# A change to a kernel

A Trainium2 kernel in raw Bass. Each change is traced through the code before it is run; then its result is given, and at the end why.

## The inputs

From the reference program:

~~~python
D_MODEL = 1024
BATCH = 1
SEQ = 256
DEPTH = 1
D_MIX = D_MODEL
ATTN_WIDTH = D_MIX // 2
HGRN_WIDTH = D_MIX - ATTN_WIDTH
ATTN_HEAD_DIM = 64
N_Q_HEADS = ATTN_WIDTH // ATTN_HEAD_DIM
N_KV_HEADS = 2
KV_WIDTH = N_KV_HEADS * ATTN_HEAD_DIM
WINDOW = 128
ATTN_BLOCK = 128
HGRN_HEAD_DIM = 128
N_HGRN_HEADS = HGRN_WIDTH // HGRN_HEAD_DIM
HGRN_CHUNK = 64
N_EXPERTS = 32
TOP_K = 4
D_EXPERT = D_MODEL
SWIGLU_LIMIT = 7.0
SWIGLU_ALPHA = 1.702
LN_EPS = 1e-5
RMS_EPS = 1e-6
DEEPNORM_ALPHA = (2.0 * DEPTH) ** 0.25
DEEPNORM_BETA = (8.0 * DEPTH) ** -0.25
IN_WIDTHS = (ATTN_WIDTH, KV_WIDTH, KV_WIDTH, HGRN_WIDTH, HGRN_WIDTH, HGRN_WIDTH, HGRN_WIDTH, HGRN_WIDTH)
IN_COLS = sum(IN_WIDTHS)
IN_SPLITS = tuple(int(c) for c in np.cumsum(IN_WIDTHS)[:-1])
kernel_name = 'hymba_swa_hgrn2_moe_encoder'
_drawn_inputs = setup_inputs
def setup_inputs(seed: int = 0) -> dict:
    key = jax.random.key(seed)
    ks = jax.random.split(key, 20)
    f32 = jnp.float32
    nrm = lambda k, shape, sc: jax.random.normal(k, shape, f32) * sc
    col_scale = jnp.concatenate([
        jnp.full((w,), sc, f32) for w, sc in zip(
            IN_WIDTHS, (1.0, 1.0, DEEPNORM_BETA, 1.0, DEEPNORM_BETA, 1.0, 1.0, 1.0))])
    return {
        'x': nrm(ks[0], (BATCH, SEQ, D_MODEL), 1.0),
        'emb_ln_g': 1.0 + nrm(ks[1], (D_MODEL,), 0.02),
        'emb_ln_b': nrm(ks[2], (D_MODEL,), 0.02),
        'w_in': nrm(ks[3], (DEPTH, D_MODEL, IN_COLS), D_MODEL ** -0.5) * col_scale,
        'attn_sink': nrm(ks[4], (DEPTH, N_Q_HEADS), 0.5),
        'hgrn_lb_logits': nrm(ks[5], (2, DEPTH + 1, HGRN_WIDTH), 0.1),
        'hgrn_norm_g': 1.0 + nrm(ks[6], (DEPTH, HGRN_WIDTH), 0.02),
        'w_out': nrm(ks[7], (DEPTH, D_MIX, D_MODEL), D_MIX ** -0.5 * DEEPNORM_BETA),
        'ln1_g': 1.0 + nrm(ks[8], (DEPTH, D_MODEL), 0.02),
        'ln1_b': nrm(ks[9], (DEPTH, D_MODEL), 0.02),
        'w_router': nrm(ks[10], (DEPTH, D_MODEL, N_EXPERTS), D_MODEL ** -0.5),
        'b_router': nrm(ks[11], (DEPTH, N_EXPERTS), 0.01),
        'w_up': nrm(ks[12], (DEPTH, N_EXPERTS, D_MODEL, 2 * D_EXPERT), D_MODEL ** -0.5),
        'b_up': nrm(ks[13], (DEPTH, N_EXPERTS, 2 * D_EXPERT), 0.01),
        'w_down': nrm(ks[14], (DEPTH, N_EXPERTS, D_EXPERT, D_MODEL), D_EXPERT ** -0.5 * DEEPNORM_BETA),
        'b_down': nrm(ks[15], (DEPTH, N_EXPERTS, D_MODEL), 0.01),
        'ln2_g': 1.0 + nrm(ks[16], (DEPTH, D_MODEL), 0.02),
        'ln2_b': nrm(ks[17], (DEPTH, D_MODEL), 0.02),
    }
def setup_inputs(seed=0):
    import zlib
    import numpy as np
    out = dict(_drawn_inputs(seed))
    spreads = {}
    factors = {'attn_sink': 4.59,
     'hgrn_norm_g': 4.64,
     'b_router': 2.935,
     'b_up': 8.0,
     'b_down': 8.0,
     'ln2_g': 2.864,
     'ln2_b': 2.874}
    for name, (base, spread) in spreads.items():
        noise = np.random.default_rng([zlib.crc32(name.encode()), seed]).standard_normal(out[name].shape)
        drawn = base * np.exp(spread * noise) if base else spread * noise
        out[name] = __import__('jax').numpy.asarray(drawn.astype(out[name].dtype))
    for name, factor in factors.items():
        out[name] = (out[name] * factor).astype(out[name].dtype)
    return out
~~~

## The kernel

This version passes the check below. Parts that the changes do not touch are left out, as marked.

~~~python
from contextlib import ExitStack
import concourse.bass as bass
from concourse import mybir
F32 = mybir.dt.float32
F32R = mybir.dt.float32r
BF16 = mybir.dt.bfloat16
I32 = mybir.dt.int32
U32 = mybir.dt.uint32
ALU = mybir.AluOpType
ACT = mybir.ActivationFunctionType
AX_X = mybir.AxisListType.X
P = 128
TOPK = 4
WINDOW = 128
HG_CHUNK = 64
# ... lines 16 to 21 left out
def counted(eng, sem):
    state = {"n": 0}
    def tick(ins):
        state["n"] += 1
        ins.then_inc(sem, 1)
    def settle():
        eng.wait_ge(sem, state["n"])
    def link(ins):
        tick(ins)
        settle()
    return link, tick, settle, state
def encoder_layer(nc, x, emb_ln_g, emb_ln_b, w_in, attn_sink, hgrn_lb_logits, hgrn_norm_g, w_out,
                  ln1_g, ln1_b, w_router, b_router, w_up, b_up, w_down, b_down, ln2_g, ln2_b, out):
    D = x.shape[2]
    KT = D // P
    TT = x.shape[1] // P
    TOK = TT * P
    NE = w_router.shape[2]
    FF = w_down.shape[2]
    HQ = attn_sink.shape[1]
    DH, NG = 64, 2
    QPG = HQ // NG
    HW = hgrn_norm_g.shape[1]
    NH = HW // P
    NC = TOK // HG_CHUNK
# ... lines 47 to 50 left out
    CW = 4 * FF
# ... lines 52 to 58 left out
    SPLIT = range(1, 7)
    with ExitStack() as ctx:
        def sb(name, shape, dt=F32):
            return ctx.enter_context(nc.sbuf_tensor(name, shape, dt))
        def sem(name):
            return ctx.enter_context(nc.semaphore(name))
        bank = [ctx.enter_context(nc.psum_tensor(f"bank{i}", [P, 512], F32)) for i in range(8)]
        BUFS = 11
# ... lines 67 to 73 stand in the diff
                nc.sbuf_tensor("wbuf", [P, 2, CW], F32) as wbuf, \
                nc.sbuf_tensor("tail_mem", [P, 2 * CW], F32) as tail_mem, \
                nc.sbuf_tensor("late", [P, CW], F32) as late:
# ... lines 77 to 79 left out
        halves = ring[:, :, :].rearrange("p c (a n) -> p (c a) n", a=2)
        hT = late[:, 0:KT * TOK].rearrange("p (k n) -> p k n", k=KT)
# ... lines 82 to 90 stand in the diff
        state3 = halves[:, 3, 0:1024].rearrange("p (d n) -> p d n", d=2)
        scanm = wide(7)
# ... lines 93 to 95 left out
        actT = bench[:, 1024:1536]
        bias = actT
# ... lines 98 to 104 stand in the diff
        glu, lin, sig = (bench[:, o:o + 512] for o in (1536, 3072, 3584))
        act_ = sig
# ... lines 107 to 116 left out
        def w_raw(u):
            i = u % WBUF // 2
            return (wbuf[:, i - 1, :] if i else bench)[:, u % 2 * 2048:(u % 2 + 1) * 2048]
# ... lines 120 to 126 stand in the diff
        lncat = tail_mem[:, 4 * NH * TOK:]
# ... lines 128 to 136 stand in the diff
        qaT = mixa[:, 1024:2048].rearrange("p (j n) -> p j n", j=HQ // 2)
        FIXED = NE - 2
# ... lines 139 to 164 left out
        st = sb("st", [P, TT, 2, 6])
        mv = sb("mv", [P, TT, 2])
# ... lines 167 to 173 stand in the diff
        m8 = sb("m8", [P, TT, 8])
        i8 = sb("i8", [P, TT, 8], U32)
# ... lines 176 to 187 left out
        ln1b = (glu, dist[:, :, :].rearrange("p t n -> p (t n)"))
        bsel = sb("bsel", [P, SLOTS], BF16)
        trio = sb("trio", [P, NE])
        putT = sb("putT", [P, TOK])
        names = ("x_in0 x_in1 emb_in rows_in ln1_in ln2_in par_in "
                 "wout_in bias_in braw_in bias_left bup_split bup_in zeroed consts h_ready lb_ps proj_done job_done logf_ready logf_in exps_in "
                 "k_ready var_ready std_ready zg_sig mx_ready prob_ready prob_shared rec_cat rms_std mix_half "
# ... lines 195 to 200 stand in the diff
        win_in = [sem(f"win_in{i}") for i in range(WBUF)]
        proj_read = [sem(f"proj_read{i}") for i in range(len(GROUPS))]
# ... lines 203 to 209 left out
        STEPS = [("hT", 0, 0), ("hT", 0, 1), ("first", 0, 0), ("hT", 1, 0), ("hT", 1, 1), ("first", 0, 1), ("first", 1, 0)]
        STEPS += [("first", 1, 1), ("proj", "qa", 1), ("proj", "kv", 0)] + two_of("zf0") + two("score", 0) + two("score", 1)
        STEPS += two_of("zf1") + two("pT", 0) + two("score", 2)
        STEPS += two_of("qh") + two("pT", 1) + two("score", 3)
        STEPS += [("proj", "ih", 0), ("pv", 0, 0), ("proj", "ih", 1)] + two("pT", 2) + two("kpT", 0)
# ... lines 215 to 222 stand in the diff
        def job_is_done(eng, j):
            eng.wait_ge(s["job_done"], J[j] + 1)
        def job_is_read(eng, j):
            eng.wait_ge(job_read[J[j] % 4], J[j] // 4 + 1)
        def job_bank(j):
            return bank[J[j] % 4]
        def read(ins, j):
            ins.then_inc(job_read[J[j] % 4], 1)
        rank_bank = (bank[1], bank[6])
# ... lines 232 to 240 stand in the diff
            return ap.rearrange("p (h c n) -> p c h n", h=2, c=2)[:, c]
        def pair(name, c):
# ... lines 243 to 246 left out
        w_out_v = w_out[0].rearrange("(k p) n -> p k n", p=P)
# ... lines 248 to 286 left out
        def load_chunk(sp, n):
            sp.dma_start(buffer(n), source(*what(n))).then_inc(chunk_in[n % BUFS], 16)
# ... lines 289 to 297 left out
        def _(sp):
            for t in range(TT):
                sp.dma_start(X[:, t, :], x_v[:, t, :]).then_inc(s[f"x_in{t}"], 16)
            for u, (name, h) in enumerate(UNITS):
                if u == WBUF:
                    for i in range(3):
                        sp.dma_start(braw[i * NE:(i + 1) * NE, :], b_up[0]).then_inc(s["braw_in"], 16)
                if u >= WBUF:
                    sp.wait_ge(s["proj_done"], u - WBUF + 1)
# ... lines 307 to 310 left out
                sp.dma_start(w_raw(u).rearrange("p (k n) -> p k n", k=KT),
                             w_in_v[:, :, c0:c0 + 256]).then_inc(win_in[u % WBUF], 16)
            sp.wait_ge(s["proj_done"], len(UNITS) - 3)
            for g in range(NG):
                sp.dma_start(wbuf[g * DH:(g + 1) * DH, 0, :].rearrange("p (k n) -> p k n", k=QPG),
# ... lines 316 to 348 stand in the diff
            for c in range(2):
                sp.dma_start(bias[c * SLOTS:c * SLOTS + NE, :], b_down[0][:, c * 512:(c + 1) * 512]).then_inc(s["bias_in"], 16)
# ... lines 351 to 383 left out
        def _(pool):
# ... lines 385 to 413 left out
                   allow_small_or_imprecise_dtypes=True))
# ... lines 415 to 420 stand in the diff
        CONSTS, EPS_CONSTS, IDENT_CONSTS = 12, 2, 3
        @block.scalar
        def _(act):
            a = nc.scalar
            link, tick, settle, _ = counted(act, s["act_step"])
# ... lines 426 to 437 left out
            act.wait_ge(s["consts"], EPS_CONSTS)
# ... lines 439 to 453 left out
            def high(u):
                act.wait_ge(win_in[u % WBUF], 16 * (u // WBUF + 1))
                if u - 4 in SPLIT:
                    act.wait_ge(s["proj_done"], u - 4 + 1)
                a.copy(w_high(u), w_raw(u)).then_inc(s["w_high_ready"], 1)
            high(1)
            for i in range(2):
                for t in range(TT):
                    job_is_read(act, ("hT", t, i))
                a.copy(h_high[:, 4 * i:4 * i + 4, :], hT[:, 4 * i:4 * i + 4, :]).then_inc(s["h_high_ready"], 1)
# ... lines 464 to 470 left out
            for i, g in enumerate((ln1_g, ln1_b)):
                act.dma_start(ln1rows[i * KT:(i + 1) * KT, :], g[0].rearrange("(k p) -> k p", p=P)).then_inc(s["ln1rows_in"], 16)
            act.wait_ge(s["lbm_ready"], 1)
            a.activation(lbe[:, :, :, :], lbe[:, :, :, :], ACT.Exp).then_inc(s["lb_exp"], 1)
            def sig_gate(d):
                name = f"zf{d}"
                unit_is_done(act, name)
                tick(a.activation(tiles_of(hg[d]["k"], 0), pair(name, 0), ACT.Sigmoid))
# ... lines 479 to 492 stand in the diff
                    sc = score[b % 2][:, j * TOK:(j + 1) * TOK]
                    tick(a.activation(sc, sc, ACT.Exp, bias=nm[:, b % 2, j:j + 1], scale=DH ** -0.5,
                                      accum_out=den[:, b % 2, j:j + 1]))
                settle()
                a.activation(es[:, b % 2, :], es[:, b % 2, :], ACT.Exp).then_inc(s["prob_ready"], 1)
            def probs_turned(b):
                if b == 2:
                    job_is_done(act, ("pv", 0, 0))
# ... lines 501 to 510 stand in the diff
                    read(a.copy(kpt(d)[:, t, :], job_bank(("kpT", d, t))[:, :]), ("kpT", d, t))
            def sig_out(t):
                unit_is_done(act, "zg")
                a.activation(gz[:, t, :], proj_bank("zg", t)[:, :], ACT.Sigmoid).then_inc(s["zg_sig"], 1)
# ... lines 515 to 520 stand in the diff
            unit_is_done(act, "qa")
            q4 = qaT.rearrange("p j n -> p (j n)")
            tick(a.copy(tiles_of(q4, 0), pair("qa", 0)))
            a.copy(tiles_of(q4, 1), pair("qa", 1)).then_inc(proj_read[GI["qa"]], 1)
# ... lines 525 to 533 left out
            log_gate(1)
            exps(0)
# ... lines 536 to 553 stand in the diff
                for h in range(NH):
                    w = slice(h * P, (h + 1) * P)
                    ins = a.activation(scanm[:, t * HW + h * P:t * HW + (h + 1) * P], job_bank(("o", t, 0))[:, w], ACT.Square,
                                       accum_out=ssq[:, t, h:h + 1])
# ... lines 558 to 567 stand in the diff
            turned("x1T", 1, 0)
            turned("x1T", 1, 1)
# ... lines 570 to 575 left out
            def tokens_out(p, b=0):
                act.wait_ge(s["gath_done"], p + 1)
                a.copy(xg, bank[b][:, :]).then_inc(s["xg_ready"], 1)
# ... lines 579 to 582 left out
            def activated(p):
                for n in range(2):
                    act.wait_ge(s["glu_ready"], 2 * p + n + 1)
                    w = slice(n * 256, n * 256 + 256)
                    a.activation(sig[:, w], glu[:, w], ACT.Sigmoid, scale=SIG_ALPHA).then_inc(s["sig_ready"], 1)
            def summed(used, b=2):
                act.wait_ge(s["chunk_used"], used)
                a.copy(ysb, bank[b][:, :]).then_inc(s["y_ready"], 1)
            def act_turned(p):
                act.wait_ge(s["actT_ps"], p + 1)
                a.copy(actT, bank[3][:, :]).then_inc(s["actT_ready"], 1)
            def gates_turned(p, b=2):
                act.wait_ge(s["put_ps"], p + 2)
                a.copy(putT[:, :], bank[b][:, 0:TOK]).then_inc(s["put_ready"], 1)
# ... lines 597 to 609 left out
            act.wait_ge(s["bias_in"], 32)
            act.sem_inc(s["put_ready"], 1)
            act.sem_inc(s["y_ready"], 1)
# ... lines 613 to 630 left out
        def _(dve):
            v = nc.vector
            link, tick, settle, vstate = counted(dve, s["dve_step"])
# ... lines 634 to 642 left out
            def centred(t):
                dve.wait_ge(s["std_ready"], t + 1)
                link(v.reciprocal(rstd[:, t:t + 1], rstd[:, t:t + 1]))
                v.tensor_scalar(X[:, t, :], X[:, t, :], mv[:, t, 0:1], rstd[:, t:t + 1], ALU.subtract,
                                ALU.mult).then_inc(s["h_ready"], 1)
# ... lines 648 to 650 left out
                    ins = v.tensor_scalar(hT[:, 4 + k, t * P:(t + 1) * P], job_bank(("hT", t, 1))[:, k * P:(k + 1) * P],
                                          embT[:, 0, 4 + k:5 + k], embT[:, 1, 4 + k:5 + k], ALU.mult, ALU.add)
# ... lines 653 to 660 left out
            dve.wait_ge(s["lb_ps"], 1)
# ... lines 662 to 670 left out
            def low(u):
                dve.wait_ge(s["w_high_ready"], u - SPLIT[0] + 1)
                v.tensor_tensor(w_low(u), w_raw(u), w_high(u).bitcast(F32), ALU.subtract).then_inc(s["w_low_ready"], 1)
            low(1)
            for i in range(2):
# ... lines 676 to 679 left out
                v.tensor_tensor(h_low[:, k4, :], hT[:, k4, :], h_high[:, k4, :].bitcast(F32),
                                ALU.subtract).then_inc(s["h_low_ready"], 1)
# ... lines 682 to 686 left out
            v.tensor_tensor(lbe[:, :, :, :], lbt[:, :, :, :],
                            lbs[:, :, :].unsqueeze(2).broadcast_to([P, 2, 2, NH]), ALU.subtract).then_inc(s["lbm_ready"], 1)
            dve.wait_ge(s["consts"], CONSTS)
# ... lines 690 to 710 left out
            dve.sem_inc(proj_read[GI["kv"]], 1)
            low(5)
            low(6)
            def bias_rest(r, n):
                dve.wait_ge(s["bup_split"], 2 * n - 1)
                v.tensor_tensor(braw[r, :], braw[r, :], bsplit16[r, :], ALU.subtract).then_inc(s["bias_left"], 1)
            def cseq(ap):
                return ap.rearrange("p (c n) -> p c n", n=HG_CHUNK)
            def gates(d):
                dve.wait_ge(proj_read[GI[f"zf{d}"]], 1)
                B = hg[d]
                for h in range(NH):
                    w = slice(h * TOK, (h + 1) * TOK)
# ... lines 724 to 741 stand in the diff
                tick(v.tensor_copy(tiles_of(qhT, 1), pair("qh", 1)))
                settle()
# ... lines 744 to 758 stand in the diff
                    job_is_done(dve, ("pT", b - 2, 1))
                for h in range(2):
# ... lines 761 to 779 left out
            def shared(b):
                dve.wait_ge(s["prob_ready"], b + 1)
                link(v.tensor_tensor(den[:, b % 2, :], den[:, b % 2, :], es[:, b % 2, :], ALU.add))
                link(v.reciprocal(rden[:, b % 2, :], den[:, b % 2, :]))
                sc = score[b % 2].rearrange("p (j n) -> p j n", j=QPG)
# ... lines 785 to 790 stand in the diff
                                           (maskF, maskB)[d][:, 0:HG_CHUNK].bitcast(I32).unsqueeze(1).broadcast_to([P, NH, HG_CHUNK]),
                                           job_bank(("aT", d, t))[:, 0:NH * HG_CHUNK].rearrange("p (h n) -> p h n", h=NH)),
                         ("aT", d, t))
            def states(d, i):
                job_is_done(dve, ("kv", d, i))
                ps, c = job_bank(("kv", d, i)), chunk_of(d, i)
                if i == 0:
                    ins = v.tensor_copy(S(d, 0), ps[:, :])
                else:
                    job_is_read(dve, ("kv", d, i - 1))
# ... lines 801 to 807 stand in the diff
                read(ins, ("kv", d, i))
# ... lines 809 to 823 left out
            unit_is_done(dve, "ih")
            tick(v.tensor_copy(ih[:, 0, :], proj_bank("ih", 0)[:, :]))
# ... lines 826 to 831 stand in the diff
            def each(i):
                return lnT[:, i, :].unsqueeze(2).broadcast_to([P, KT, NE])
            job_is_done(dve, ("lnT", 0, 0))
            link(v.tensor_copy(lnT[:, :, :], job_bank(("lnT", 0, 0))[:, 0:2 * KT].rearrange("p (m k) -> p m k", m=2)))
            dve.sem_inc(job_read[J["lnT", 0, 0] % 4], 1)
            dve.wait_ge(s["proj_done"], len(UNITS))
            link(v.tensor_tensor(wtmp, wr[:, :, :], each(1), ALU.mult))
            tick(v.tensor_reduce(gb[:, 1, :], wtmp.rearrange("p k e -> p e k"), AX_X, ALU.add))
# ... lines 840 to 856 stand in the diff
            link(v.tensor_scalar(gmean[:, :], gsum[:, 0:NE], 1.0 / D, None, ALU.mult))
            dve.sem_inc(job_read[J["gsum", 0, 0] % 4], 1)
            v.tensor_tensor(wr[:, :, :], wr[:, :, :], gmean[:, :].unsqueeze(1).broadcast_to([P, KT, NE]),
                            ALU.subtract).then_inc(s["router_in"], 1)
            for t in range(TT):
                dve.wait_ge(s["rms_std"], t + 1)
                link(v.reciprocal(rr[:, t, :], rr[:, t, :]))
                for h in range(NH):
                    tick(v.scalar_tensor_tensor(
                        out=rec[:, t, h * P:(h + 1) * P],
                        in0=job_bank(("o", t, 0))[:, h * P:(h + 1) * P],
                        scalar=rr[:, t, h:h + 1], in1=gz[:, t, h * P:(h + 1) * P], op0=ALU.mult, op1=ALU.mult))
# ... lines 869 to 877 stand in the diff
                there = aside[:, w] if t == 0 else X[:, t, w]
                v.scalar_tensor_tensor(out=there, in0=X[:, t, w], scalar=DEEP_ALPHA, in1=bank[4 + 2 * t + n][:, :],
                                       op0=ALU.mult, op1=ALU.add).then_inc(s["pre_ready"], 1)
# ... lines 881 to 895 left out
            def normed(t, n):
                w = slice(n * 512, n * 512 + 512)
                v.scalar_tensor_tensor(out=X[:, t, w], in0=X[:, t, w], scalar=rstd[:, t:t + 1],
                                       in1=ln1b[n], op0=ALU.mult, op1=ALU.add).then_inc(s["x1_ready"], 1)
            def logits(t):
# ... lines 901 to 908 left out
                v.tensor_reduce(mask[:, t, :], hot[:, 0, t, :, :].rearrange("p j e -> p e j"), AX_X,
                                ALU.add).then_inc(s["mask_ready"], 1)
            def keys(t):
# ... lines 912 to 915 left out
                v.tensor_scalar(key[:, t, :], key[:, t, :], -NOT_HERE, None, ALU.add).then_inc(s["key_ready"], 1)
# ... lines 917 to 919 left out
            dve.wait_ge(s["proj_done"], len(UNITS))
# ... lines 921 to 941 left out
            v.tensor_copy(bsel[:, :], trio[:, 0:1].broadcast_to([P, SLOTS])).then_inc(s["picked"], 1)
# ... lines 943 to 945 left out
            dve.sem_inc(s["top_ready"], 1)
# ... lines 947 to 954 left out
            v.tensor_reduce(gate[:, :, :], hot[:, 1, :, :, :].rearrange("p t j e -> p t e j"), AX_X,
                            ALU.add).then_inc(s["gate_ready"], 1)
# ... lines 957 to 960 left out
            v.tensor_reduce(cnt[:, 4:5], cnt[:, 1:4], AX_X, ALU.add).then_inc(s["ex_ready"], 1)
# ... lines 962 to 992 left out
            def expert_pass(p, here, following, first=False, last=False):
# ... lines 994 to 1011 left out
                for n in range(2):
# ... lines 1013 to 1015 left out
                    v.scalar_tensor_tensor(out=lin[:, w], in0=lin[:, w], scalar=1.0, in1=glu[:, w],
                                           op0=ALU.add, op1=ALU.mult).then_inc(s["dve_step"], 1)
# ... lines 1018 to 1034 left out
            for t in range(TT):
# ... lines 1036 to 1043 left out
                for n in range(2):
                    w = slice(n * 512, n * 512 + 512)
                    v.scalar_tensor_tensor(out=X[:, t, w], in0=X[:, t, w], scalar=rstd[:, t:t + 1],
                                           in1=ln2p[:, 1, w], op0=ALU.mult, op1=ALU.add).then_inc(s["y_normed"], 1)
        @block.tensor
        def _(pe):
            mm = nc.tensor.matmul
            tr = nc.tensor.transpose
            pe.wait_ge(s["consts"], IDENT_CONSTS)
# ... lines 1053 to 1060 left out
            def project(name, half):
# ... lines 1062 to 1074 left out
                def rounded(outs, columns=True):
                    high, low = (x.rearrange("p (k n) -> p k n", k=KT) for x in (w_high(u), w_low(u)))
                    for i, (wp, hp) in enumerate(((high, h_high), (low, h_high), (high, h_low))):
                        if i == 0:
                            pe.wait_ge(s["w_high_ready"], u - SPLIT[0] + 1)
                            pe.wait_ge(s["h_high_ready"], 2)
                        elif i == 1:
                            pe.wait_ge(s["w_low_ready"], u - SPLIT[0] + 1)
# ... lines 1083 to 1103 left out
                ins.then_inc(s["proj_done"], 1)
            def first_unit(t, i):
# ... lines 1106 to 1113 left out
                if (t, i) == (1, 1):
                    ins.then_inc(s["proj_done"], 1)
# ... lines 1116 to 1132 stand in the diff
                    ins.then_inc(s["mix_half"], 1)
            def chunk_rows(c):
                return slice(HG_CHUNK * (c % 2), HG_CHUNK * (c % 2) + HG_CHUNK)
            def recur(o, t):
# ... lines 1137 to 1146 left out
                pe.wait_ge(s["S_ready"], 2)
# ... lines 1148 to 1156 left out
            def scores_of(b):
                t, g = BATCH[b]
                for q in range(2):
                    for i in range(2):
# ... lines 1161 to 1163 left out
                        if q == 1:
                            ins.then_inc(s["job_done"], 1)
            def chunk_states(i):
                for h in range(NH):
                    w = slice(h * P, (h + 1) * P)
                    for d in range(2):
# ... lines 1170 to 1172 left out
                        if h == NH - 1:
                            ins.then_inc(s["job_done"], 1)
            for step in STEPS:
                kind, d, i = step
# ... lines 1177 to 1198 left out
                if kind in ("score", "kv") and J[step] >= 3:
                    pe.wait_ge(job_read[(J[step] + 1) % 4], (J[step] + 1) // 4)
                if J[step] >= 4:
                    pe.wait_ge(job_read[J[step] % 4], J[step] // 4)
                keep_warm(b, WARM.get(step, (0, 0))[0])
                if step == ("hT", 0, 0):
                    pe.wait_ge(s["rows_in"], 48)
                    tr(bank[7][:, 0:32], rows[:, :], ident[0:32, 0:32]).then_inc(s["lb_ps"], 1)
                keep_warm(b, WARM.get(step, (0, 0))[1])
                if kind == "hT":
                    pe.wait_ge(s["h_ready"], d + 1)
# ... lines 1210 to 1214 left out
                elif kind == "catT":
                    pe.wait_ge(s["rec_cat"], d - 1)
# ... lines 1217 to 1318 left out
            def up_weights(p, c):
                if isinstance(p, int):
                    by, count = landed[up_at(p, c)]
# ... lines 1322 to 1325 left out
            def down_weights(p, c, last):
# ... lines 1327 to 1330 left out
                if isinstance(p, int):
                    by, count = landed[down_at(p, c)]
# ... lines 1333 to 1463 left out
    for i, (shape, dtype) in enumerate(_OUTS):
# ... lines 1465 to 1470 left out
~~~

## The check

Each version is built for the chip and then run in the instruction-level simulator with its race detector on. The run must end, and the outputs must be finite and agree with the reference within bounds. A version can fail by a data race, a semaphore race, a deadlock, NaN or inf, wrong values, a read of memory that it has not written, or a refusal by the build. The simulator fills memory that was never written with NaN and refuses most reads of bytes that still belong to an earlier tile.

## Change 1, to the kernel above

~~~diff
--- before.py
+++ after.py
@@ -67,7 +67,8 @@
         with nc.sbuf_tensor("bench_r", [P, 1, CW], F32R) as bench_r, \
                 nc.sbuf_tensor("ring_r", [P, CHUNKS, CW], F32R) as ring_r, \
                 nc.sbuf_tensor("wbuf_r", [P, 2, CW], F32R) as wbuf_r, \
-                nc.sbuf_tensor("tail_r", [P, 2 * CW], F32R) as tail_r:
+                nc.sbuf_tensor("tail_r", [P, 2 * CW], F32R) as tail_r, \
+                nc.sbuf_tensor("late_r", [P, CW], F32R) as late_r:
             pass
         with nc.sbuf_tensor("bench3", [P, 1, CW], F32) as bench3, \
                 nc.sbuf_tensor("ring", [P, CHUNKS, CW], F32) as ring, \
@@ -82,9 +83,7 @@
         half = ring[:, :, :].rearrange("p c (a n) -> p (c a) n", a=4)
         def wide(i):
             return half[:, i, :]
-        hg = [dict(k=wide(8 + d * 4), C=wide(9 + d * 4), qrel=wide(10 + d * 4), krel=wide(11 + d * 4),
-                   A=wide(20 + d * 2), qe=wide(21 + d * 2), Dl=wide(16 + d * 2), kp=wide(17 + d * 2))
-              for d in range(2)]
+        hg = [dict(k=wide(8 + d), qrel=wide(10 + d), qe=wide(12 + d), krel=wide(14 + d), kp=wide(17 + d)) for d in range(2)]
         score = [wide(0), wide(1)]
         probT = [wide(2), wide(3)]
         state = halves[:, 2, :].rearrange("p (d i n) -> p d i n", d=2, i=2)
@@ -98,7 +97,7 @@
         bup = bench[:, 2048:3072]
         bup16 = bup.bitcast(BF16)
         braw = halves[0:3 * NE, 2, :]
-        bsplit = halves[:, 3, 0:1024]
+        bsplit = wide(16)
         bsplit16 = bsplit.bitcast(BF16)
         aside = bench[:, 3072:4096]
         ln1g = bench[:, 512:1536]
@@ -120,7 +119,7 @@
         halves_r = ring_r[:, :, :].rearrange("p c (a n) -> p (c a) n", a=2)
         h_high, h_low = (tail_r[:, o:o + KT * TOK].rearrange("p (k n) -> p k n", k=KT) for o in (2 * NH * TOK, 4 * NH * TOK + 2 * D))
         def w_high(u):
-            return halves_r[:, 6 + (u - SPLIT[0]) % 4, :]
+            return halves_r[:, (10, 11, 8, 9)[(u - SPLIT[0]) % 4], :]
         def w_low(u):
             i = u % WBUF // 2
             return (wbuf_r[:, i - 1, :] if i else bench_r[:, 0, :])[:, u % 2 * 2048:(u % 2 + 1) * 2048]
@@ -128,9 +127,13 @@
         lnp = lncat[:, 0:2 * D].rearrange("p (i n) -> p i n", i=2)
         ln2p = ring[:, 0, 0:2 * D].rearrange("p (i n) -> p i n", i=2)
         kpad = lnp[:, 0, :].rearrange("p (g o n) -> p g o n", g=NG, o=2)
-        attT = lncat[:, 2 * D:3 * D].rearrange("p (k n) -> p k n", n=TOK)
-        rec = lncat[:, 3 * D:4 * D].rearrange("p (t n) -> p t n", t=TT)
         mixa = tail_mem[:, 0:4 * NH * TOK]
+        attT = mixa[:, 1024:2048].rearrange("p (k n) -> p k n", n=TOK)
+        rec = mixa[:, 0:1024].rearrange("p (t n) -> p t n", t=TT)
+        att_low = tail_r[:, 1024:2048].rearrange("p (k n) -> p k n", n=TOK)
+        rec_low = tail_r[:, 2048:3072].rearrange("p (t k n) -> p t k n", t=TT, k=4)
+        cat_high = late_r[:, 0:KT * TOK].rearrange("p (k n) -> p k n", k=KT)
+        out_high = (ring_r[:, 5, :], tail_r[:, CW:2 * CW])
         qhT = mixa[:, 0:1024]
         ih = mixa[:, 3072:4096].rearrange("p (t n) -> p t n", t=TT)
         gz = mixa[:, 2048:3072].rearrange("p (t n) -> p t n", t=TT)
@@ -167,7 +170,7 @@
         rstd = sb("rstd", [P, TT])
         mx = sb("mx", [P, QPG])
         nm, den, es, rden = (sb(n, [P, 2, QPG]) for n in ("nm", "den", "es", "rden"))
-        decay = sb("decay", [P, 2, NH * NC])
+        edge = sb("edge", [P, 2, 3, NH * NC])
         ssq = sb("ssq", [P, TT, NH])
         rr = sb("rr", [P, TT, NH])
         lg = sb("lg", [P, TT, NE])
@@ -195,6 +198,7 @@
                  "mix_done hT_params h_high_ready h_low_ready w_high_ready w_low_ready ln1rows_in gsum_in router_in pre_ready x1_ready logit_done top_ready g4_ready mask_ready gate_ready "
                  "rank_done ex_ready route_done key_ready sel_ready plan_ps plan_ready lbm_ready lb_exp "
                  "kpT_ready aT_ready S_ready chunk_used picked put_ps gath_done xg_ready xT_ps actT_ps "
+                 "out_high_ready out_low_ready att_high_ready att_low_ready rec_high_ready rec_low_ready "
                  "half_in0 half_in1 last_in0 last_in1 scat_done plan_read put_ready xT_ready actT_ready y_ready glu_ready lin_ready sig_ready act_ready "
                  "y_normed stored dve_step act_step pool_step tail_step").split()
         s = {n: sem(n) for n in names}
@@ -215,8 +219,8 @@
         STEPS += [("proj", "zg", 0)] + two("kpT", 1) + two("aT", 0) + two("aT", 1) + [("lnT", 0, 0)] + two("pT", 3)
         STEPS += [("proj", "zg", 1), ("pv", 1, 0), ("kv", 0, 0), ("kv", 1, 0)]
         STEPS += [("kv", 0, 1), ("kv", 1, 1), ("mix", 1, (0, 0)), ("kv", 0, 2), ("kv", 1, 2), ("mix", 1, (0, 1)), ("gsum", 0, 0)]
-        STEPS += [("o", 0, 0), ("mix", 0, (0, 0)), ("mix", 0, (0, 1)), ("catT", 2, 0), ("o", 1, 0)]
-        STEPS += [("mix", 0, (1, 0)), ("catT", 3, 0), ("mix", 0, (1, 1)), ("mix", 1, (1, 0)), ("mix", 1, (1, 1))]
+        STEPS += [("o", 0, 0), ("o", 1, 0), ("mix", 0, (0, 0)), ("catT", 2, 0), ("mix", 0, (0, 1)), ("catT", 3, 0)]
+        STEPS += [("mix", 0, (1, 0)), ("mix", 0, (1, 1)), ("mix", 1, (1, 0)), ("mix", 1, (1, 1))]
         STEPS += two("x1T", 0) + two("x1T", 1) + two("logit", 0) + two("logit", 1)
         jobs = [x for x in STEPS if x[0] not in ("first", "proj", "mix", "logit")]
         J = {j: n for n, j in enumerate(jobs)}
@@ -232,9 +236,9 @@
         def proj_bank(name, i):
             return bank[4 + 2 * (GI[name] % 2) + i]
         def kpt(d):
-            return hg[d]["Dl"].rearrange("p (t n) -> p t n", t=TT)
+            return hg[d]["k"].rearrange("p (t n) -> p t n", t=TT)
         def a_of(d):
-            return hg[d]["A"][:, 0:TT * NH * HG_CHUNK].rearrange("p (t h n) -> p t h n", t=TT, h=NH)
+            return hg[d]["krel"][:, 0:TT * NH * HG_CHUNK].rearrange("p (t h n) -> p t h n", t=TT, h=NH)
         def unit_is_done(eng, name, half=1):
             eng.wait_ge(s["proj_done"], UI[name, half if (name, 1) in UI else 0] + 1)
         def tiles_of(ap, c):
@@ -316,33 +320,30 @@
                              w_out[0][g * QPG * DH:(g + 1) * QPG * DH, :].rearrange("(k p) n -> p k n", p=DH)).then_inc(s["wout_in"], 16)
             sp.wait_ge(s["proj_done"], len(UNITS) - 1)
             sp.dma_start(wbuf[:, 1, :].rearrange("p (k n) -> p k n", k=4), w_out_v[:, 4:8, :]).then_inc(s["wout_in"], 16)
-            job_is_done(sp, ("aT", 1, TT - 1))
-            load_chunk(sp, 2)
             sp.wait_ge(s["bup_split"], 4)
             sp.wait_ge(s["zeroed"], 1)
             sp.dma_start(bup, bsplit).then_inc(s["bup_in"], 16)
-            load_chunk(sp, 3)
             sp.wait_ge(s["proj_done"], len(UNITS))
             sp.wait_ge(s["mx_ready"], len(BATCH))
             sp.dma_start(ln1g, ln1_g[0].partition_broadcast(P)).then_inc(s["ln1_in"], 16)
             for i, half in enumerate(ln1b):
                 sp.dma_start(half, ln1_b[0][i * 512:(i + 1) * 512].partition_broadcast(P)).then_inc(s["ln1_in"], 16)
-            for t in range(TT):
-                job_is_read(sp, ("pv", t, 0))
+            job_is_done(sp, ("pv", 1, 0))
             load_chunk(sp, 0)
             job_is_done(sp, ("kv", 1, NC - 2))
+            load_chunk(sp, 2)
+            sp.wait_ge(s["bup_in"], 16)
             load_chunk(sp, 4)
+            job_is_done(sp, ("o", 1, 0))
+            load_chunk(sp, 3)
+            sp.wait_ge(s["rec_cat"], TT)
+            load_chunk(sp, 1)
             sp.wait_ge(s["mix_half"], TT)
-            load_chunk(sp, 6)
-            sp.wait_ge(s["job_done"], J["o", 1, 0] + 1)
-            load_chunk(sp, 5)
-            sp.wait_ge(s["rec_cat"], TT)
-            for n in (1, 8):
+            for n in (5, 6):
                 load_chunk(sp, n)
-            sp.wait_ge(s["job_done"], J["catT", 3, 0] + 1)
-            load_chunk(sp, 9)
             sp.wait_ge(s["mix_done"], 2 * TT)
-            load_chunk(sp, 7)
+            for n in (7, 8, 9):
+                load_chunk(sp, n)
             sp.wait_ge(s["x1_ready"], 2 * TT)
             load_chunk(sp, 10)
             sp.wait_ge(s["zeroed"], 2)
@@ -415,6 +416,7 @@
             const(g.memset(esel[:, :], 0.0))
             const(g.memset(putT[:, :], 0.0))
             zero, _, _, _ = counted(pool, s["zeroed"])
+            pool.wait_ge(s["proj_done"], 4)
             zero(g.memset(bsplit[3 * NE:P, :], 0.0))
             pool.wait_ge(s["x1_ready"], 2 * TT)
             zero(g.memset(bias, 0.0))
@@ -479,14 +481,13 @@
                 a.activation(tiles_of(hg[d]["k"], 1), pair(name, 1), ACT.Sigmoid).then_inc(proj_read[GI[name]], 1)
             def log_gate(d):
                 act.wait_ge(s["logf_ready"], d + 1)
-                a.activation(hg[d]["C"], hg[d]["qe"], ACT.Ln).then_inc(s["logf_in"], 1)
+                a.activation(hg[d]["krel"], hg[d]["qe"], ACT.Ln).then_inc(s["logf_in"], 1)
             def exps(d):
-                act.wait_ge(s["exps_in"], 2 * d + 1)
-                a.activation(hg[d]["qrel"], hg[d]["A"], ACT.Exp).then_inc(s["k_ready"], 1)
-                a.activation(hg[d]["krel"], hg[d]["A"], ACT.Exp, scale=-1.0).then_inc(s["k_ready"], 1)
-                act.wait_ge(s["exps_in"], 2 * d + 2)
-                a.activation(hg[d]["kp"], hg[d]["Dl"], ACT.Exp).then_inc(s["k_ready"], 1)
-                a.activation(hg[d]["qe"], hg[d]["C"], ACT.Exp).then_inc(s["k_ready"], 1)
+                act.wait_ge(s["exps_in"], d + 1)
+                a.activation(edge[:, d, :, :], edge[:, d, :, :], ACT.Exp).then_inc(s["k_ready"], 1)
+                a.activation(hg[d]["qrel"], hg[d]["krel"], ACT.Exp).then_inc(s["k_ready"], 1)
+                act.wait_ge(s["k_ready"], 3 * d + 2)
+                a.activation(hg[d]["krel"], hg[d]["krel"], ACT.Exp, scale=-1.0).then_inc(s["k_ready"], 1)
             def probs(b):
                 act.wait_ge(s["mx_ready"], b + 1)
                 for j in range(QPG):
@@ -501,10 +502,14 @@
                 for h in range(2):
                     job_is_done(act, ("pT", b, h))
                     read(a.copy(probT[b % 2][:, h * 512:(h + 1) * 512], job_bank(("pT", b, h))[:, :]), ("pT", b, h))
-            def attended(t):
-                job_is_done(act, ("pv", t, 0))
-                read(a.copy(attT[:, :, t * P:(t + 1) * P],
-                            job_bank(("pv", t, 0))[:, :].rearrange("p (k n) -> p k n", k=QPG)), ("pv", t, 0))
+            def turned_to(dst, kind, i):
+                job_is_done(act, (kind, i, 0))
+                return a.copy(dst, job_bank((kind, i, 0))[:, :].rearrange("p (k n) -> p k n", k=4))
+            def out_high_part(half):
+                act.wait_ge(s["wout_in"], (32, 48)[half])
+                for i in range(2):
+                    w = slice(i * CW // 2, (i + 1) * CW // 2)
+                    a.copy(out_high[half][:, w], wbuf[:, half, w]).then_inc(s["out_high_ready"], 1)
             def k_turned(d):
                 job_is_done(act, ("kpT", d, TT - 1))
                 for t in range(TT):
@@ -515,6 +520,7 @@
             def bias_part(r, n):
                 if n == 0:
                     act.wait_ge(s["braw_in"], 48)
+                    act.wait_ge(s["proj_done"], 4)
                 else:
                     act.wait_ge(s["bias_left"], n)
                 a.copy(bsplit16[r, :], braw[r, :]).then_inc(s["bup_split"], 1)
@@ -536,18 +542,23 @@
             probs(2)
             probs_turned(1)
             exps(1)
-            attended(0)
+            read(turned_to(attT[:, :, 0:P], "pv", 0), ("pv", 0, 0))
             probs(3)
             probs_turned(2)
             k_turned(0)
+            out_high_part(0)
+            k_turned(1)
             bias_part(slice(NE, 2 * NE), 1)
             bias_part(slice(2 * NE, 3 * NE), 1)
-            k_turned(1)
             probs_turned(3)
             bias_part(slice(2 * NE, 3 * NE), 2)
-            attended(1)
+            unit_is_done(act, "zg")
+            turned_to(cat_high[:, 0:4, P:2 * P], "pv", 1).then_inc(s["att_high_ready"], 1)
+            job_is_read(act, ("pv", 0, 0))
+            a.copy(cat_high[:, 0:4, 0:P], attT[:, :, 0:P]).then_inc(s["att_high_ready"], 1)
             sig_out(0)
             sig_out(1)
+            out_high_part(1)
             preload(ACT.Sqrt)
             for t in range(TT):
                 job_is_done(act, ("o", t, 0))
@@ -558,10 +569,8 @@
                     tick(ins)
                 settle()
                 a.activation(rr[:, t, :], ssq[:, t, :], ACT.Sqrt, bias=epsc[:, 1:2], scale=1.0 / P).then_inc(s["rms_std"], 1)
-                if t == 0:
-                    job_is_done(act, ("catT", 2, 0))
-                    read(a.copy(hT[:, 4:8, 0:P], job_bank(("catT", 2, 0))[:, :].rearrange("p (k n) -> p k n", k=4)),
-                         ("catT", 2, 0))
+            for t in range(TT):
+                turned_to(cat_high[:, 4:8, t * P:(t + 1) * P], "catT", 2 + t).then_inc(s["rec_high_ready"], 1)
             ln_std(1, 0)
             turned("x1T", 0, 0)
             turned("x1T", 0, 1)
@@ -724,18 +733,20 @@
                     tick(v.tensor_scalar(B["qe"][:, w], B["k"][:, w], oml[:, d, h:h + 1], lb[:, d, h:h + 1], ALU.mult, ALU.add))
                 settle()
                 v.tensor_scalar(B["k"], B["qe"], -1.0, 1.0, ALU.mult, ALU.add).then_inc(s["logf_ready"], 1)
+            def along(d, i):
+                return edge[:, d, i, :].unsqueeze(2).broadcast_to([P, NH * NC, HG_CHUNK])
             def rescaled(d):
                 B = hg[d]
                 dve.wait_ge(s["logf_in"], d + 1)
                 way = slice(None, None, -1) if d else slice(None)
-                link(v.tensor_tensor_scan(B["C"][:, way], scanm, B["C"][:, way], 0.0, ALU.mult, ALU.add))
+                link(v.tensor_tensor_scan(B["krel"][:, way], scanm, B["krel"][:, way], 0.0, ALU.mult, ALU.add))
                 last, ref = (HG_CHUNK - 1, HG_CHUNK // 2) if d == 0 else (0, HG_CHUNK - 1 - HG_CHUNK // 2)
-                C3 = cseq(B["C"])
-                shape = [P, NH * NC, HG_CHUNK]
-                v.tensor_tensor(cseq(B["A"]), C3, C3[:, :, ref:ref + 1].broadcast_to(shape),
-                                ALU.subtract).then_inc(s["exps_in"], 1)
-                v.tensor_tensor(cseq(B["Dl"]), C3[:, :, last:last + 1].broadcast_to(shape), C3,
-                                ALU.subtract).then_inc(s["exps_in"], 1)
+                C3 = cseq(B["krel"])
+                tick(v.tensor_copy(edge[:, d, 0, :], C3[:, :, ref]))
+                tick(v.tensor_copy(edge[:, d, 2, :], C3[:, :, last]))
+                tick(v.tensor_tensor(edge[:, d, 1, :], C3[:, :, last], C3[:, :, ref], ALU.subtract))
+                settle()
+                v.tensor_tensor(C3, C3, along(d, 0), ALU.subtract).then_inc(s["exps_in"], 1)
             def q_in():
                 unit_is_done(dve, "qh")
                 tick(v.tensor_copy(tiles_of(qhT, 0), pair("qh", 0)))
@@ -744,15 +755,12 @@
                 dve.sem_inc(proj_read[GI["qh"]], 1)
             def scaled(d):
                 B = hg[d]
-                dve.wait_ge(s["k_ready"], 4 * d + 4)
-                last = HG_CHUNK - 1 if d == 0 else 0
-                tick(v.tensor_copy(decay[:, d, :], cseq(B["qe"])[:, :, last]))
-                v.tensor_tensor(B["kp"], B["kp"], B["k"], ALU.mult).then_inc(s["kpT_ready"], 1)
+                dve.wait_ge(s["k_ready"], 3 * d + 3)
+                v.tensor_tensor(B["krel"], B["krel"], B["k"], ALU.mult).then_inc(s["aT_ready"], 1)
                 v.tensor_tensor(B["qrel"], B["qrel"], qhT, ALU.mult).then_inc(s["aT_ready"], 1)
-                v.tensor_tensor(B["krel"], B["krel"], B["k"], ALU.mult).then_inc(s["aT_ready"], 1)
-                tick(v.memset(a_of(d), 0.0))
-                settle()
-                v.tensor_tensor(B["qe"], B["qe"], qhT, ALU.mult).then_inc(s["S_ready"], 1)
+                dve.wait_ge(s["aT_ready"], 2 * d + 2)
+                v.tensor_tensor(cseq(B["kp"]), cseq(B["krel"]), along(d, 1), ALU.mult).then_inc(s["kpT_ready"], 1)
+                v.tensor_tensor(cseq(B["qe"]), cseq(B["qrel"]), along(d, 0), ALU.mult).then_inc(s["S_ready"], 1)
             def scores(b):
                 t, g = BATCH[b]
                 if b >= 2:
@@ -785,6 +793,8 @@
                 v.tensor_tensor(sc, sc, rden[:, b % 2, :].unsqueeze(2).broadcast_to([P, QPG, TOK]),
                                 ALU.mult).then_inc(s["prob_shared"], 1)
             def masked(d):
+                job_is_done(dve, ("aT", d, TT - 1))
+                link(v.memset(a_of(d), 0.0))
                 for t in range(TT):
                     job_is_done(dve, ("aT", d, t))
                     read(v.copy_predicated(a_of(d)[:, t, :, :],
@@ -801,7 +811,7 @@
                     for h in range(NH):
                         w = slice(h * P, (h + 1) * P)
                         ins = v.scalar_tensor_tensor(out=S(d, i)[:, w], in0=S(d, i - 1)[:, w],
-                                                     scalar=decay[:, d, h * NC + c:h * NC + c + 1], in1=ps[:, w],
+                                                     scalar=edge[:, d, 2, h * NC + c:h * NC + c + 1], in1=ps[:, w],
                                                      op0=ALU.mult, op1=ALU.add)
                         if h < NH - 1:
                             tick(ins)
@@ -826,6 +836,17 @@
             v.tensor_copy(ih[:, 1, :], proj_bank("ih", 1)[:, :]).then_inc(proj_read[GI["ih"]], 1)
             shared(3)
             bias_rest(slice(0, 3 * NE), 1)
+            def out_low_part(half, i):
+                dve.wait_ge(s["out_high_ready"], 2 * half + i + 1)
+                w = slice(i * CW // 2, (i + 1) * CW // 2)
+                v.tensor_tensor(wbuf_r[:, half, w], wbuf[:, half, w], out_high[half][:, w].bitcast(F32),
+                                ALU.subtract).then_inc(s["out_low_ready"], 1)
+            def turned_low(dst, kind, i, high, ready, count):
+                dve.wait_ge(s[f"{ready}_high_ready"], count)
+                return v.tensor_tensor(dst, job_bank((kind, i, 0))[:, :].rearrange("p (k n) -> p k n", k=4),
+                                       high.bitcast(F32), ALU.subtract)
+            out_low_part(0, 0)
+            out_low_part(0, 1)
             masked(0)
             masked(1)
             bias_rest(slice(2 * NE, 3 * NE), 2)
@@ -840,17 +861,24 @@
             link(v.tensor_tensor(wr[:, :, :], wr[:, :, :], each(0), ALU.mult))
             link(v.tensor_reduce(gb[:, 0, :], wr[:, :, :].rearrange("p k e -> p e k"), AX_X, ALU.add))
             dve.sem_inc(s["gsum_in"], 1)
-            dve.wait_ge(s["bup_in"], 16)
-            states(0, 0)
-            states(1, 0)
+            job_is_done(dve, ("pv", 1, 0))
+            att_high = cat_high[:, 0:4, :]
+            ins = turned_low(att_low[:, :, P:2 * P], "pv", 1, att_high[:, :, P:2 * P], "att", 1)
+            read(ins, ("pv", 1, 0))
+            dve.sem_inc(s["att_low_ready"], 1)
+            dve.wait_ge(s["bup_split"], 4)
+            for i in range(NC - 1):
+                for d in range(2):
+                    states(d, i)
+            dve.wait_ge(s["att_high_ready"], 2)
+            v.tensor_tensor(att_low[:, :, 0:P], attT[:, :, 0:P], att_high[:, :, 0:P].bitcast(F32),
+                            ALU.subtract).then_inc(s["att_low_ready"], 1)
             for t in range(TT):
                 dve.wait_ge(s["zg_sig"], t + 1)
                 link(v.tensor_tensor(gz[:, t, :], gz[:, t, :], proj_bank("zg", t)[:, :], ALU.mult))
                 link(v.tensor_tensor(gz[:, t, :], gz[:, t, :], normg[:, :], ALU.mult))
             dve.sem_inc(proj_read[GI["zg"]], 1)
-            for i in range(1, NC - 1):
-                for d in range(2):
-                    states(d, i)
+            out_low_part(1, 0)
             job_is_done(dve, ("gsum", 0, 0))
             gsum = job_bank(("gsum", 0, 0))
             tick(v.tensor_tensor(br[:, :], gsum[:, NE:2 * NE], br[:, :], ALU.add))
@@ -869,9 +897,12 @@
                 settle()
                 dve.sem_inc(s["rec_cat"], 1)
                 dve.sem_inc(job_read[J["o", t, 0] % 4], 1)
-            job_is_done(dve, ("catT", 3, 0))
-            read(v.tensor_copy(hT[:, 4:8, P:2 * P], job_bank(("catT", 3, 0))[:, :].rearrange("p (k n) -> p k n", k=4)),
-                 ("catT", 3, 0))
+                if t == 0:
+                    out_low_part(1, 1)
+            for t in range(TT):
+                job_is_done(dve, ("catT", 2 + t, 0))
+                read(turned_low(rec_low[:, t, :, :], "catT", 2 + t, cat_high[:, 4:8, t * P:(t + 1) * P], "rec", t + 1),
+                     ("catT", 2 + t, 0))
             def summed(t, n):
                 dve.wait_ge(s["mix_done"], 2 * t + n + 1)
                 w = slice(n * 512, n * 512 + 512)
@@ -1116,17 +1147,26 @@
             def mix_out(t, part_, n):
                 if part_ == 0 and n == 0:
                     pe.wait_ge(proj_read[GI["zg" if t == 0 else "ih"]], 1)
-                    pe.wait_ge(s["wout_in"], 48)
-                if n == 0:
-                    if part_ == 0:
-                        for i in range(TT):
-                            job_is_read(pe, ("pv", i, 0))
+                tok = slice(t * P, (t + 1) * P)
+                c_high = cat_high[:, 4 * part_:4 * part_ + 4, tok]
+                c_low = rec_low[:, t, :, :] if part_ else att_low[:, :, tok]
+                for i, (wp, cp) in enumerate(((out_high[part_], c_high), (wbuf_r[:, part_, :], c_high),
+                                              (out_high[part_], c_low))):
+                    if i == 0:
+                        pe.wait_ge(s["out_high_ready"], 2 * part_ + 2)
+                        if part_:
+                            pe.wait_ge(s["rec_high_ready"], t + 1)
+                        else:
+                            pe.wait_ge(s["att_high_ready"], 2 - t)
+                    elif i == 1:
+                        pe.wait_ge(s["out_low_ready"], 2 * part_ + 2)
+                    elif part_:
+                        job_is_read(pe, ("catT", 2 + t, 0))
                     else:
-                        job_is_read(pe, ("catT", 2 + t, 0))
-                for k in range(4 * part_, 4 * part_ + 4):
-                    ins = mm(bank[4 + 2 * t + n][:, :], (attT if part_ == 0 else hT)[:, k, t * P:(t + 1) * P],
-                             wbuf[:, k // 4, (k % 4) * D + n * 512:(k % 4) * D + (n + 1) * 512],
-                             start=(k == 0), stop=(k == KT - 1))
+                        pe.wait_ge(s["att_low_ready"], 2 - t)
+                    for k in range(4):
+                        ins = mm(bank[4 + 2 * t + n][:, :], cp[:, k, :], wp[:, k * D + n * 512:k * D + (n + 1) * 512],
+                                 start=(part_ == 0 and i == 0 and k == 0), stop=(part_ == 1 and i == 2 and k == 3))
                 if part_ == 1:
                     ins.then_inc(s["mix_done"], 1)
                 elif n == 1:
~~~

### Trace

1. The hunks in order.
- `late_r` alias added; `hg` packed into wides 8 to 15, 17 and 18; `bsplit` moves to wide(16).
- `w_high` moves to halves 10, 11, 8, 9. `attT` and `rec` move into `mixa`; `att_low`, `rec_low`, `cat_high`, `out_high` are new.
- `decay` becomes `edge`; six semaphores are added; the tail of STEPS is reordered; `kpt` uses k and `a_of` uses krel.
- SP chunk loads are reordered; Pool and `bias_part` gain a `proj_done` wait of 4.
- ScalarE: new `exps`, `turned_to`, `out_high_part`. VectorE: new `rescaled`, `scaled`, `masked`, `out_low_part`, `turned_low`, with `states` moved earlier.
- TensorE: `mix_out` becomes three split products.

2. Does `w_high` collide with the new homes? Units are qa 0-1, kv 2, zf0 3-4, zf1 5-6, qh 7-8, ih 9-10, zg 11-12. `w_high(3)` is half 8, wides 16 and 17; `w_high(4)` is wides 18 and 19. `bsplit` in wide 16 is written by Pool and by `bias_part` after `proj_done` 4, so unit 3 is done. kp(0)=17 and kp(1)=18 are written in `scaled`, after the matching zf units were finished for the gates. `w_high(5)` and `w_high(6)` reuse halves 10 and 11 after `proj_done` 2 and 3. Closed.

3. Is the gate algebra kept? krel holds C, then C-ref; `edge` holds exp(ref), exp(last-ref), exp(last). qrel·exp(ref) is exp(C)·q; krel·exp(last-ref) is exp(last-C)·k. The three `edge` writes are ticked and settled before `exps_in`. ScalarE reads krel into qrel, waits `k_ready` at 3d+2, then overwrites krel: counts 1, 2, 3 and 4, 5, 6, all from one engine. VectorE waits 3d+3. `aT_ready` at 2d+2 covers both inputs of kp and qe. These values hold.

4. `a_of` overlays krel while TensorE reads krel for aT. `masked(d)` first waits `job_is_done(dve, ("aT", d, TT - 1))`, then links the memset. VectorE's own read of krel for kp is earlier, and the `link` waits in `shared(3)`, which VectorE passes before `masked`, cover it. `kpt` overlays k: `k_turned` waits for kpT, whose source kp was written after k was last read on VectorE. Ordered.

5. Could the aT change lock? aT(0,0) to aT(1,1) reuse the banks of kpT(0,0) to kpT(1,1), read by `k_turned`. `out_high_part(0)` stands between the two `k_turned` calls and needs only a DMA issued after `proj_done` 10. `masked` reads come before lnT and pT(3) need the banks. kv(0,1) needs pv(1,0) read; VectorE does that before `states`, after `att_high_ready` 1, which needs ScalarE past zg, finished earlier on TensorE. `bup_split` reaches 4 through `bias_left` 2, issued earlier on VectorE. No cycle in the printed lines.

6. Overlays in the tail: `attT` lies on qaT, but all four scores precede pv(0,0) in STEPS. `att_low` for token tile 1 uses columns P:2P, beside `attT` tile 0; tile 0 is then replaced in place by one instruction. `rec` lies on qhT, last used in `scaled`. `rec_low` lies on gz, written after both rec tiles. `out_high[1]` covers kpad and `h_low`; ScalarE is past zg by then. `cat_high` covers hT, also after zg. Nothing open here.

7. Chunk loads: 0 after pv(1,0); 2 after the last kv; 4 after `bup_in`; 3 after o(1); 1 after `rec_cat`; 5 and 6 after both `mix_half`; 7, 8, 9 after all `mix_done`. Each follows the final TensorE reader of its bytes.

8. Now `wout_in`. Its sources on SP are: after `sp.wait_ge(s["proj_done"], len(UNITS) - 3)`, which is 10, two DMAs into `wbuf` 0 (partitions 0-63 and 64-127), 16 each; after `sp.wait_ge(s["proj_done"], len(UNITS) - 1)`, which is 12, one DMA into `wbuf` 1, 16 more. The old sole printed wait in `mix_out` was 48, the full total, so it did not matter which DMA landed first. The new `out_high_part` has `act.wait_ge(s["wout_in"], (32, 48)[half])`, so half 0 waits for 32 out of a possible 48.

9. Can the third DMA be in flight while 32 is awaited? SP has no wait for `wout_in` between the second and third. The third needs only `proj_done` 12, the end of unit 11, ("proj","zg",0). That unit reads `wbuf` 1, whose w_in load was issued before the w_out DMAs, and writes the banks freed by qh. It depends on neither w_out landing nor `out_high_part(0)`. In STEPS it precedes the kpT(1) pair, while ScalarE still has `probs(3)`, `probs_turned(2)` and `k_turned(0)` ahead of the wait. All three can be outstanding together.

10. Does the common queue fix the order? The Trainium skill's DMA page says that completion is not FIFO per issuing engine and warns that two DMAs sharing one semaphore can fill one another's count. So 32 can be met by DMAs 1 and 3, or by a mix of partial increments, while a 64-partition half of `wbuf` 0 is stale. The copy `a.copy(out_high[half][:, w], wbuf[:, half, w])` then reads unlanded bytes. Other printed waits take the total (48 for `braw_in`, 32 for `bias_in`), and separate names such as `x_in0` and `x_in1` cover partial arrivals; this one does neither.

11. Remaining: the half 1 wait of 48 is the total and is sound. `mix_out` waits `out_high_ready` 2 and 4 and `out_low_ready` 2 and 4, each from one engine in order. `att_high_ready` 1 for t=1 and 2 for t=0 matches ScalarE's order, tile 1 first. The start flag is set once per bank, at part 0, i 0, k 0.

12. Weighing: layout, arithmetic and progress close. The wait of 32 on `wout_in` is unordered with the third DMA's increments on any schedule, since no dependency separates them. The forecast is a semaphore race at `out_high_part(0)`; a stale read of `wbuf` is its possible consequence and ranks behind it.

Verdict before the run: it fails with a semaphore race (chance of passing: 14 in 100).

### Result

The version failed with a semaphore race.

~~~text
SemaphoreRace: SP (I-83) increments semaphore 107:wout_in from 32 to 48 and is not ordered after Activation (I-661)'s wait for it >= 32, which can be met by SP (I-80) (incremented it to 16), SP (I-81) (incremented it to 32) and also by SP (I-81) (incremented it to 32) and this update: on hardware the wait may pass after either.
~~~

## Trying a fix

Steps 8 to 10 found it: I-80 and I-81 are the two loads of `wbuf` 0, I-83 the load of `wbuf` 1, and I-661 the wait for 32. The repair must order I-83 after both counted increments; no other printed wait shows this slip.

~~~diff
--- before.py
+++ after.py
@@ -320,4 +320,5 @@
                              w_out[0][g * QPG * DH:(g + 1) * QPG * DH, :].rearrange("(k p) n -> p k n", p=DH)).then_inc(s["wout_in"], 16)
             sp.wait_ge(s["proj_done"], len(UNITS) - 1)
+            sp.wait_ge(s["wout_in"], 32)
             sp.dma_start(wbuf[:, 1, :].rearrange("p (k n) -> p k n", k=4), w_out_v[:, 4:8, :]).then_inc(s["wout_in"], 16)
             sp.wait_ge(s["bup_split"], 4)
~~~

SP now issues the third load only after both loads of `wbuf` 0 have completed, so only their increments can meet ScalarE's wait for 32. The new wait needs only DMAs that SP issued earlier, so it adds no cycle, and the total of 48 stands. No semaphore or memory is added. The main risk is a second fault in the moved tail that the race hid, such as an overlay resting on a left-out line. Chance of passing: 77 in 100.

The patched version passed the check.

The run confirms the forecast in the simulator; the patched version was not run on a chip. The patch cures the race but adds more order than needed: it gives up the overlap of the `wbuf` 1 load with the two `wbuf` 0 loads. "The repair must order I-83 after both counted increments" is false: a semaphore of its own for the third load would also do, at that `then_inc` and in `out_high_part`.

## Why change 1 failed

A wait for part of a DMA semaphore's total is safe when each increment it does not count is ordered after the wait or after the counted ones. Before the change `mix_out` awaited the full total. A chip would be exposed too: by the Trainium skill's DMA page completion is not FIFO per issuing engine, so `a.copy(out_high[half][:, w], wbuf[:, half, w])` could copy unlanded weights; not run.

The trace in hindsight. The forecast before the first run was right, and by the real cause; steps 8 to 10 decided it.

Step 10 is false in "Other printed waits take the total": `act.wait_ge(win_in[u % WBUF], 16 * (u // WBUF + 1))` waits for part of a slot's total, and is sound because SP issues the slot's next load only after a `proj_done` wait.

Step 2 rested on left-out lines for the unit numbering, steps 5 and 6 for some waits and readers, and step 7 for the chunk layout. The patched version passes with those lines unchanged, which settles them for the simulator only.

To carry over. When a change adds a wait for part of a DMA semaphore's total, list every increment of it and check that each one the wait does not count is ordered after that wait or after the increments it counts; otherwise the count does not name which work is done.
